# A change to a kernel

A Trainium2 kernel in Tile for eight cores. Each change is traced through the code before it is run; then its result is given, and at the end why.

## The inputs

From the reference program:

~~~python
D_MODEL = 1024
BATCH = 1
SEQ = 256
DEPTH = 2
HEAD_DIM = 64
N_HEADS = D_MODEL // HEAD_DIM
D_MIX = N_HEADS * HEAD_DIM
H_A = N_HEADS // 2
H_B = N_HEADS - H_A
H_C = N_HEADS // 2
H_D = N_HEADS - H_C
D_FF = 256 * ((8 * D_MODEL + 3 * 256 - 1) // (3 * 256))
FFN_RES_WEIGHT = 0.5
Q_BLOCK = 128
MOBA_BLOCK = 256
MOBA_TOPK = 3
MOBA_Q_BLOCK = 64
DILATED_BRANCHES = ((128, 1), (512, 4), (2048, 16))
ROPE_THETA = 10000.0
RMS_EPS = 1e-6
N_EVEN = (DEPTH + 1) // 2
N_ODD = DEPTH // 2
kernel_name = 'hybrid_sb_moba_fox_dilated_macaron'
_drawn_inputs = setup_float32
def setup_float32(seed: int = 0) -> dict:
    key = jax.random.key(0)
    ks = jax.random.split(key, 20)
    def normal(k, shape, scale):
        return jax.random.normal(k, shape, jnp.float32) * scale
    def gain(k, shape):
        return 1.0 + 0.02 * jax.random.normal(k, shape, jnp.float32)
    return {
        'x': normal(ks[0], (BATCH, SEQ, D_MODEL), 1.0),
        'norm_ffn1': gain(ks[1], (DEPTH, D_MODEL)),
        'ffn1_w_gate': normal(ks[2], (DEPTH, D_MODEL, D_FF), D_MODEL ** -0.5),
        'ffn1_w_up': normal(ks[3], (DEPTH, D_MODEL, D_FF), D_MODEL ** -0.5),
        'ffn1_w_down': normal(ks[4], (DEPTH, D_FF, D_MODEL), D_FF ** -0.5),
        'norm_mix': gain(ks[5], (DEPTH, D_MODEL)),
        'w_in_ab': normal(ks[6], (N_EVEN, D_MODEL, 3 * D_MIX), D_MODEL ** -0.5),
        'g_q_b': gain(ks[7], (N_EVEN, HEAD_DIM)),
        'g_k_b': gain(ks[8], (N_EVEN, HEAD_DIM)),
        'w_in_cd': normal(ks[9], (N_ODD, D_MODEL, 3 * D_MIX + H_C), D_MODEL ** -0.5),
        'b_f': normal(ks[10], (N_ODD, H_C), 0.1),
        'g_q_c': gain(ks[11], (N_ODD, HEAD_DIM)),
        'g_k_c': gain(ks[12], (N_ODD, HEAD_DIM)),
        'g_q_d': gain(ks[13], (N_ODD, HEAD_DIM)),
        'g_k_d': gain(ks[14], (N_ODD, HEAD_DIM)),
        'w_out': normal(ks[15], (DEPTH, D_MIX, D_MODEL), D_MIX ** -0.5),
        'norm_ffn2': gain(ks[16], (DEPTH, D_MODEL)),
        'ffn2_w_gate': normal(ks[17], (DEPTH, D_MODEL, D_FF), D_MODEL ** -0.5),
        'ffn2_w_up': normal(ks[18], (DEPTH, D_MODEL, D_FF), D_MODEL ** -0.5),
        'ffn2_w_down': normal(ks[19], (DEPTH, D_FF, D_MODEL), D_FF ** -0.5),
    }
def setup_float32(seed=0):
    import zlib
    import numpy as np
    out = dict(_drawn_inputs(seed))
    spreads = {}
    factors = {'norm_ffn1': 4.433,
     'norm_mix': 3.46,
     'g_q_b': 8.0,
     'g_k_b': 8.0,
     'b_f': 6.388,
     'g_q_c': 21.405,
     'g_k_c': 22.801,
     'g_q_d': 8.0,
     'g_k_d': 8.0,
     'norm_ffn2': 5.673}
    for name, (base, spread) in spreads.items():
        noise = np.random.default_rng([zlib.crc32(name.encode()), seed]).standard_normal(out[name].shape)
        drawn = base * np.exp(spread * noise) if base else spread * noise
        out[name] = __import__('jax').numpy.asarray(drawn.astype(out[name].dtype))
    for name, factor in factors.items():
        out[name] = (out[name] * factor).astype(out[name].dtype)
    return out
def setup_inputs():
    return {k: jnp.asarray(v).astype(jnp.bfloat16) for k, v in setup_float32(0).items()}
~~~

## The kernel

This version passes the check below.

~~~python
import numpy as np
import ml_dtypes
import concourse.bass as bass
from concourse import mybir
ALL = ("core_a", "core_b", "hbm")
BF = mybir.dt.bfloat16
F16 = mybir.dt.float16
F32 = mybir.dt.float32
ACT = mybir.ActivationFunctionType
ALU = mybir.AluOpType
AX = mybir.AxisListType
EPS = 1e-6
NEG = -1.0e30
HSC = 1.0 / 16.0
GROUPS = [list(range(8))]
def input_shard_spec():
    return {
        "ffn1_w_gate": (None, None, ALL),
        "ffn1_w_up": (None, None, ALL),
        "ffn1_w_down": (None, None, ALL),
        "ffn2_w_gate": (None, None, ALL),
        "ffn2_w_up": (None, None, ALL),
        "ffn2_w_down": (None, None, ALL),
        "norm_mix": (None, ALL),
        "norm_ffn2": (None, ALL),
        "w_out": (None, None, ALL),
        "b_f": (None, ALL),
    }
def _tables():
    i = np.arange(128)
    ident = np.eye(128)
    tri = (i[:, None] <= i[None, :]).astype(np.float64)
    causal = np.where(i[None, :] <= i[:, None], 0.0, NEG)
    strict = np.where(i[None, :] < i[:, None], 0.0, NEG)
    def mult(d):
        m = (d <= 128).astype(int) + ((d % 4 == 0) & (d <= 512)) + ((d % 16 == 0) & (d <= 2048))
        return np.where(d >= 0, m, 0)
    d_diag = i[:, None] - i[None, :]
    lm = [np.where(mult(d) > 0, np.log(np.maximum(mult(d), 1)), NEG) for d in (128 + d_diag, d_diag)]
    hi = [m.astype(ml_dtypes.bfloat16).astype(np.float64) for m in lm]
    lo = [np.where(m < -1.0, 0.0, m - h) for m, h in zip(lm, hi)]
    b = np.concatenate([ident, tri, causal, strict, hi[0], hi[1], lo[0], lo[1]], axis=1)
    inv = 1.0 / (10000.0 ** (np.arange(0, 64, 2, dtype=np.float32) / 64))
    ang = np.arange(256, dtype=np.float32)[:, None] * inv[None, :].astype(np.float32)
    cos, sin = np.cos(ang), np.sin(ang)
    cs = np.concatenate([cos, cos, -sin, sin], axis=1).reshape(2, 128, 128).transpose(1, 0, 2)
    return b.astype(ml_dtypes.bfloat16), np.ascontiguousarray(cs.astype(np.float32))
def kernel(tc, ins, outs):
    nc = tc.nc
    btab, cstab = _tables()
    btab_d = nc.inline_tensor(btab, name="btab")
    cs_d = nc.inline_tensor(cstab, name="cstab")
    x_in, out = ins["x"][0], outs[0][0]
    with tc.sbuf_pool(name="cst", bufs=1) as cst, tc.sbuf_pool(name="wp", bufs=3) as wp, \
            tc.sbuf_pool(name="wk", bufs=2) as wk, tc.psum_pool(name="pp", bufs=1) as pp:
        def T(shape, dt, name):
            return cst.tile(shape, dt, name=name)
        def W(shape, dt, name, bufs=2):
            return wk.tile(shape, dt, name=name, bufs=bufs)
        xg = [[T([128, 8, 128], F16, f"xg{i}_{h}") for h in range(2)] for i in range(5)]
        sg = [[T([128, 8, 1], F32, f"sg{i}_{h}") for h in range(2)] for i in range(5)]
        og = [[T([128, 8, 128], F16, f"og{i}_{h}") for h in range(2)] for i in range(2)]
        hg = [[[T([128, 8, 128], F16, f"hg{i}_{h}_{c}") for c in range(3)] for h in range(2)] for i in range(4)]
        yg = [T([128, 8, 128], BF, f"yg{h}") for h in range(2)]
        shared = [t[:] for grp in (xg, sg, og) for pair in grp for t in pair] + [t[:] for t in yg]
        shared += [t[:] for f in hg for pair in f for t in pair]
        nc.scalar.preload_act_table_set("exp_and_others")
        bt = T([128, 8, 128], BF, "bt")
        xr = wp.tile([128, 8, 384], BF, name="wdn")[:].rearrange("p a b -> p (a b)")[:, 0:2048].rearrange("p (h c) -> p h c", h=2)
        xo_r = T([128, 2, 128], BF, "xo_r")
        rows = T([8, 128], BF, "rows")
        rows2 = T([5, 128], BF, "rows2")
        grow = T([1, 385], BF, "grow")
        cs = T([128, 2, 128], F32, "cs")
        nc.scalar.dma_start(out=rows[:], in_=ins["norm_ffn1"][0].rearrange("(r c) -> r c", r=8))
        nc.sync.dma_start(out=xr[:, 0, :], in_=x_in[0:128, :])
        nc.scalar.dma_start(out=bt[:, 0, :], in_=btab_d[:, 0:128])
        nc.sync.dma_start(out=xr[:, 1, :], in_=x_in[128:256, :])
        pid = nc.sync.partition_id()
        nc.scalar.dma_start(out=rows2[1:3, :], in_=ins["norm_mix"][:, :])
        nc.scalar.dma_start(out=rows2[3:5, :], in_=ins["norm_ffn2"][:, :])
        ident = bt[:, 0, :]
        ones_r = T([1, 128], BF, "ones_r")
        nc.vector.memset(ones_r[:], 1.0)
        ones_c = T([128, 1], BF, "ones_c")
        nc.vector.memset(ones_c[:], 1.0 / 1024.0)
        ones_f = T([128, 128], F32, "ones_f")
        nc.vector.memset(ones_f[:], 1.0)
        one_t = T([128, 1], F32, "one_t")
        nc.vector.memset(one_t[:], 1.0)
        mhalf = T([128, 4], F32, "mhalf")
        nc.vector.memset(mhalf[:], -0.5)
        zer = T([128, 256], F32, "zer")
        nc.gpsimd.memset(zer[:], 0.0)
        nge = [T([128, (h + 1) * 128 + 1], F32, f"cum{h}") for h in range(2)]
        qk5 = [T([128, 5, 64], F32, f"qk5{h}") for h in range(2)]
        for h in range(2):
            nc.gpsimd.memset(qk5[h][:, 1, :], 0.0)
            nc.vector.memset(nge[h][:, (h + 1) * 128:(h + 1) * 128 + 1], 1.0)
        ss0 = [T([128, 1], F32, f"ss0_{h}") for h in range(2)]
        loads = []
        free = 15
        def load(out_ap, in_ap):
            ld = nc.sync.dma_start(out=out_ap, in_=in_ap)
            if len(loads) >= free:
                depth = 4
                tc.add_manual_dep(ld.ins, loads[-depth].ins.name,
                                  mybir.DependencyInfo(mybir.DependencyClass.Sync, mybir.DependencyReason.DATA),
                                  reason="pace weight loads")
            loads.append(ld)
        def load_ffn(nm, l):
            gf = wp.tile([128, 16 * 354 + 32], BF, name="wgu")
            g = gf[:, 0:16 * 354].rearrange("p (k s n) -> p k s n", k=8, s=2)
            if (nm, l) == ("ffn1", 1):
                for h in range(2):
                    nc.scalar.activation(g[:, 2 * h:2 * h + 2, :, 0:256], xr[:, h, :].rearrange("p (a b c) -> p a b c", a=2, b=2),
                                         ACT.Square, scale=1.0 / 32.0, accum_out=ss0[h][:])
            d = wp.tile([128, 8, 384], BF, name="wdn")
            nc.vector.memset(g[:, :, :, 352:354], 0.0)
            nc.vector.memset(gf[:, 16 * 354:], 0.0)
            srcs = [ins[f"{nm}_w_{s}"][l].rearrange("(r p) c -> p r c", p=128) for s in ("gate", "up")]
            for k in range(0, 8, 2):
                for s in range(2):
                    load(g[:, k:k + 2, s, 0:352], srcs[s][:, k:k + 2, :])
            dsrc = ins[f"{nm}_w_down"][l].rearrange("(r j) n -> j r n", j=352)
            dm = dsrc[0:336].rearrange("(p c) r n -> p r c n", c=3)
            dv = d[:].rearrange("p r (c n) -> p r c n", c=3)
            for k in range(0, 8, 2):
                load(dv[0:112, k:k + 2], dm[:, k:k + 2])
            load(dv[112:117], dsrc[336:351].rearrange("(p c) r n -> p r c n", c=3))
            load(dv[117:118, :, 0], dsrc[351:352])
            return gf, d
        def load_qkv(l):
            nm, nf = ("w_in_ab", 0) if l == 0 else ("w_in_cd", 1)
            w = cst.tile([128, 8, 384 + nf], BF, name=f"wq{l}")
            src = ins[nm][0].rearrange("(r p) c -> p r c", p=128)
            for t in range(3):
                for s in range(2):
                    col = pid * 64 + (t * 1024 + s * 512)
                    at = (2 * t + s) * 64 + (nf if t == 2 else 0)
                    load(w[:, :, at:at + 64], src[:, :, bass.ds(col, 64)])
            if nf:
                load(w[:, :, 256:257], src[:, :, bass.ds(pid + 3072, 1)])
            return w
        def load_out(l):
            w = cst.tile([128, 8, 128], BF, name=f"wo{l}")
            for s in range(2):
                load(w[s * 64:(s + 1) * 64], ins["w_out"][l][s * 512:(s + 1) * 512, :].rearrange("(r p) c -> p r c", p=64))
            return w
        NB = 5
        junk = pp.tile([128, 512], F32, name="junk", bufs=1)
        def bank(shape, dt):
            n = int(np.prod(shape[1:]))
            t = pp.tile([128, 512 if dt == F32 else 1024], dt, name="bank", bufs=NB)[0:shape[0], 0:n]
            return t.rearrange("p (a b) -> p a b", a=shape[1]) if len(shape) == 3 else t
        w_ffn = {}
        w_ffn[0] = load_ffn("ffn1", 0)
        wq, wo = {}, {}
        nc.sync.dma_start(out=rows2[0:1, :], in_=ins["norm_ffn1"][1:2, bass.ds(pid * 128, 128)])
        nc.sync.dma_start(out=xo_r[:], in_=x_in.rearrange("(h p) c -> p h c", h=2)[:, :, bass.ds(pid * 128, 128)])
        wq[0] = load_qkv(0)
        for n, nm in enumerate(("g_q_b", "g_k_b", "g_q_c", "g_q_d", "g_k_c", "g_k_d")):
            nc.sync.dma_start(out=grow[:, n * 64:(n + 1) * 64], in_=ins[nm][:, :])
        nc.sync.dma_start(out=grow[:, 384:385], in_=ins["b_f"][:, :])
        load(cs[:], cs_d[:, :, :])
        load(bt[:, 1:8, :], btab_d[:, 128:1024].rearrange("p (a c) -> p a c", a=7))
        wo[0] = load_out(0)
        w_ffn[1] = load_ffn("ffn2", 0)
        w_ffn[2] = load_ffn("ffn1", 1)
        wq[1] = load_qkv(1)
        wo[1] = load_out(1)
        class Engine:
            def __init__(self, key, eng):
                self.key, self.eng = key, eng
            def __getattr__(self, op):
                def call(out, *args, **kw):
                    n = int(np.prod(out.shape[1:]))
                    if self.key == "P":
                        us = n * (0.00205 if args[0].dtype == F32 else 0.00053)
                    elif self.key == "V":
                        if op == "reduce_max" or op == "reduce_sum":
                            n = int(np.prod(args[0].shape[1:]))
                        us = (66 + n * (2 if op == "tensor_tensor_scan" else 1)) / 960.0
                    elif self.key == "S":
                        us = 0.12 + n / 1200.0 + (0.1 if "accum_out" in kw else 0.0)
                    else:
                        us = 0.41 if n > 4 else 0.35 + 0.16 * n
                    if self.key == "P":
                        order.keep_warm()
                    order.use(self.key, us)
                    return getattr(self.eng, op)(out, *args, **kw)
                return call
        class Event:
            t = None
        class Order:
            def __init__(self):
                self.free, self.live, self.now, self.used, self.count, self.half = {}, [], 0.0, set(), 0, 0
            def use(self, key, us):
                self.free[key] = max(self.free.get(key, 0.0), self.now) + us
                self.used.add(key)
            def keep_warm(self):
                idle = self.now - self.free.get("P", self.now)
                if idle > 0.2:
                    for _ in range(min(int(idle * FILL / 0.06), 60)):
                        nc.tensor.matmul(junk[:, 0:128], ident, ident, start=True, stop=True)
                    self.free["P"] = self.now
            def done(self):
                return max([self.now] + [self.free[k] for k in self.used]) + (0.12 if self.used else 0.0)
            def start(self, gen, t=None, half=None):
                self.count += 1
                self.live.append([self.done() if t is None else t, self.half if half is None else half, self.count, gen, None, False])
            def set(self, ev, extra=0.0):
                ev.t = self.done() + extra
                return ev
            def pe(self, ev=None):
                return ("P", ev)
            def run(self):
                while self.live:
                    best = None
                    for e in self.live:
                        if e[4] is not None and e[4].t is None:
                            continue
                        t = max(e[0], e[4].t) if e[4] else e[0]
                        key = (max(t, self.free.get("P", 0.0)) if e[5] else t, e[1], e[2])
                        if best is None or key < best[0]:
                            best = (key, t, e)
                    _, t, e = best
                    self.now, self.used, self.half = t, set(), e[1]
                    try:
                        w = next(e[3])
                    except StopIteration:
                        self.live.remove(e)
                        continue
                    e[0] = self.done()
                    e[5] = isinstance(w, tuple)
                    e[4] = w[1] if e[5] else w
        order = Order()
        P, V, S, G = Engine("P", nc.tensor), Engine("V", nc.vector), Engine("S", nc.scalar), Engine("G", nc.gpsimd)
        LAT, FILL = 1.75, 0.75
        gains, gains2 = T([128, 8], F32, "gains"), T([128, 2, 5], F32, "gains2")
        identf = T([128, 128], F32, "identf")
        ident8 = T([128, 128], F32, "ident8")
        xt = [T([128, 8, 128], F16, f"xt{h}") for h in range(2)]
        ev_x, ev_rr0 = [Event(), Event()], [Event(), Event()]
        rr0 = [W([128, 128], F32, "rr") for _ in range(2)]
        xcur = [None, None]
        def first_gains():
            ps = bank([128, 8], BF)
            P.transpose(ps, rows[:], ident[0:8, 0:8])
            yield
            V.tensor_copy(gains[:], ps)
            V.tensor_copy(identf[:], ident)
        def later_gains():
            ps = bank([128, 5], BF)
            P.transpose(ps, rows2[:], ident[0:5, 0:5])
            yield
            V.tensor_copy(gains2[:, 0, :], ps)
            V.tensor_scalar(gains2[:, 1, :], ps, 0.5 / HSC, None, op0=ALU.mult)
            V.tensor_scalar(ident8[:], ident, 2.0 * HSC, None, op0=ALU.mult)
        def prepare(h):
            for q in range(2):
                ps = bank([128, 4, 128], BF)
                for k in range(4):
                    P.transpose(ps[:, k, :], xr[:, h, (q * 4 + k) * 128:(q * 4 + k + 1) * 128], ident)
                yield
                V.tensor_tensor(xt[h][:, q * 4:q * 4 + 4, :], ps,
                                gains[:, q * 4:q * 4 + 4].unsqueeze(2).to_broadcast([128, 4, 128]), op=ALU.mult)
                if q == 0:
                    V.tensor_scalar(ss0[h][:], ss0[h][:], EPS, None, op0=ALU.add)
            order.set(ev_x[h])
            yield
            yield from row_rstd(ss0[h][:], rr0[h], ev_rr0[h])
        trif = T([128, 128], F32, "trif")
        id16 = T([128, 128], F16, "id16")
        nid16 = T([128, 128], F16, "nid16")
        gb = T([128, 385], F32, "gb")
        CG, SG = {}, {}
        ev_own, ev_rope = [Event(), Event()], Event()
        def own_slice(h):
            ps = bank([128, 128], BF)
            P.transpose(ps, xo_r[:, h, :], ident)
            yield
            xcur[h] = T([128, 128], F32, f"x0_{h}")
            S.copy(xcur[h][:], ps)
            order.set(ev_own[h])
        def rope_tables():
            V.tensor_copy(id16[:], ident)
            V.tensor_scalar(nid16[:], ident, -1.0, None, op0=ALU.mult)
            gps = bank([128, 385], F32)
            P.matmul(gps, ones_r[:], grow[:], start=True, stop=True)
            yield
            S.copy(gb[:], gps)
            yield
            V.tensor_scalar(gb[:, 64:128], gb[:, 64:128], 8.0, None, op0=ALU.mult)
            V.tensor_scalar(gb[:, 256:384], gb[:, 256:384], 8.0, None, op0=ALU.mult)
            for l in range(2):
                g = gb[:, 0:128].rearrange("p (j d) -> p j d", j=2) if l == 0 else \
                    gb[:, 128:384].rearrange("p (j s d) -> p j s d", j=2, s=2)[:, :, 1, :]
                ga = g.rearrange("p j (a d) -> p j a d", a=2)
                for h in range(2):
                    yield
                    CG[l, h] = T([128, 2, 64], F32, f"cg{l}{h}")
                    SG[l, h] = T([128, 2, 64], F32, f"sg{l}{h}")
                    V.tensor_tensor(CG[l, h][:], g, cs[:, h, 0:64].unsqueeze(1).to_broadcast([128, 2, 64]), op=ALU.mult)
                    V.tensor_tensor(SG[l, h][:].rearrange("p j (a d) -> p j a d", a=2), ga[:, :, ::-1, :],
                                    cs[:, h, 64:128].rearrange("p (a d) -> p a d", a=2).unsqueeze(1).to_broadcast([128, 2, 2, 32]),
                                    op=ALU.mult)
            order.set(ev_rope)
            S.copy(trif[:], bt[:, 1, :])
        NX = 50
        ET = mybir.EngineType
        with tc.collective(replica_groups=GROUPS, shared_outs=shared, sems=NX) as cc, \
                tc.manual_schedule(engines={ET.PE, ET.Activation, ET.DVE, ET.Pool}):
            used = [0]
            def gather(dst, src, ev=None, pat="R p f -> S p R f"):
                sem = cc.sems[used[0]]
                used[0] += 1
                inc = cc.remote_dma_broadcast_einops(dst, src, remote_sem=sem, repeat=pat)
                cc.wait_inc(sem, inc, acquire=[dst])
                return order.set(ev or Event(), LAT)
            def power(ss, n, name):
                r = W([128, n], F32, name)
                G.tensor_tensor(r[:], ss, mhalf[:, 0:n], op=ALU.pow)
                return r
            def col_ss(sgt):
                ss = W([128, 1], F32, "ss")
                V.reduce_sum(ss[:], sgt[:].rearrange("p r c -> p (r c)"), axis=AX.X)
                return ss
            def row_rstd(ss, rr, ev):
                if isinstance(ss, tuple):
                    yield ss[1]
                    ss = col_ss(ss[0])[:]
                    yield
                pw = power(ss, 1, "pw")
                yield
                diag = W([128, 128], F32, "diag")
                V.tensor_scalar(diag[:], identf[:], pw[:], None, op0=ALU.mult)
                yield order.pe()
                ps = bank([128, 128], F32)
                P.matmul(ps, ones_f[:], diag[:], start=True, stop=True)
                yield
                S.copy(rr[:], ps)
                order.set(ev)
            def send_x(h, i, gcol, ps, c):
                xs = W([128, 128], F16, "xs", 4)
                sq = W([128, 128], BF, "sq")
                V.tensor_scalar(xs[:], ps, gains2[:, 0 if c == 1.0 else 1, gcol:gcol + 1], None, op0=ALU.mult)
                ev_x, ev_s = gather(xg[i][h][:], xs[:]), Event()
                S.activation(sq[:], ps, ACT.Square, scale=c)
                order.start(send_ss(h, i, sq, ps, c, ev_s))
                yield order.pe(ev_x)
                return ev_s
            def send_ss(h, i, sq, px, c, ev):
                yield
                ps = bank([128, 1], F32)
                P.matmul(ps, sq[:], ones_c[:], start=True, stop=True)
                yield
                sx = W([128, 1], F32, "sx", 4)
                V.tensor_scalar(sx[:], ps, EPS / 8.0, None, op0=ALU.add)
                gather(sg[i][h][:], sx[:], ev)
                xn = W([128, 128], F32, "xcur", 4)
                V.tensor_scalar(xn[:], px, c, None, op0=ALU.mult)
                xcur[h] = xn
            tables = {}
            def tail(h, f, c, gu, rr, ev_rr, ev_free, ev_h):
                yield ev_rr
                M = 118
                tu = W([128, 2, 128], F32, "tu", 5)
                th = W([128, 128], F32, "th", 5)
                if c == 2:
                    V.tensor_tensor(tu[0:M, 0, :], gu[0:M, 0, :], rr[0:M], op=ALU.mult)
                else:
                    V.tensor_tensor(tu[0:M], gu[0:M], rr[0:M].unsqueeze(1).to_broadcast([M, 2, 128]), op=ALU.mult)
                order.set(ev_free)
                if f == 3 and (h, c) == (0, 0):
                    yield tables["back"]
                yield
                S.activation(th[0:M], tu[0:M, 0, :], ACT.Tanh, scale=0.5)
                if c == 2:
                    V.tensor_tensor(tu[0:M, 1, :], gu[0:M, 1, :], rr[0:M], op=ALU.mult)
                    if (h, f) == (1, 2):
                        order.set(tables["tanh"])
                yield
                V.scalar_tensor_tensor(th[0:M], th[0:M], 1.0, tu[0:M, 0, :], op0=ALU.add, op1=ALU.mult)
                hs = W([128, 128], F16, "hs", 6)
                V.scalar_tensor_tensor(hs[0:M], th[0:M], 0.5 * HSC, tu[0:M, 1, :], op0=ALU.mult, op1=ALU.mult)
                gather(hg[f][h][c][0:M], hs[0:M], ev_h)
            def ffn(h, f, xt_ap, ss, last=False, kouter=False):
                rr, ev_rr = (rr0[h], ev_rr0[h]) if f == 0 else (W([128, 128], F32, "rr"), Event())
                ev_h, ev_free = [Event() for _ in range(3)], [Event() for _ in range(3)]
                wg, wd = w_ffn[f]
                gus = {}
                def mm(c, s, k, start, stop):
                    if c not in gus:
                        gus[c] = bank([128, 2, 128], F32)
                    P.matmul(gus[c][:, s, :], wg[:, (2 * k + s) * 354 + c:(2 * k + s) * 354 + c + 382:3], xt_ap[:, k, 0:128], start=start, stop=stop)
                def spawn(c):
                    order.start(tail(h, f, c, gus[c], rr, ev_rr, ev_free[c], ev_h[c]))
                if ss is not None:
                    order.start(row_rstd(ss, rr, ev_rr))
                if f == 0:
                    yield ev_x[h]
                if kouter:
                    for k in range(8):
                        for s in range(2):
                            for c in range(3):
                                mm(c, s, k, k == 0 and s == 0, k == 7 and s == 1)
                        yield
                        order.now = max(order.now, 5.7 + 1.1 * ((k + 1) // 2))
                    for c in range(3):
                        spawn(c)
                else:
                    for c in range(3):
                        for s in range(2):
                            for k in range(8):
                                mm(c, s, k, k == 0, k == 7)
                            if s == 1:
                                spawn(c)
                            yield order.pe()
                ps = pp.tile([128, 512], F32, name="y", bufs=2)[:, 0:128]
                if f == 0:
                    yield ev_own[h]
                P.matmul(ps, ident8[:], xcur[h][:], start=True, stop=False)
                for c in range(3):
                    yield order.pe(ev_h[c])
                    n = 118 if c == 0 else 117
                    for r in range(8):
                        wt, ht = wd[0:n, r, c * 128:(c + 1) * 128], hg[f][h][c][0:n, r, :]
                        if last:
                            wt, ht = ht, wt
                        P.matmul(ps, wt, ht, start=False, stop=(r == 7 and c == 2))
                yield
                return ps
            kT, qT, vv, nlf = {}, {}, {}, {}
            def head_scale(l, h, p4, sh, se, rs, ev_c, ev_rs):
                jk = W([128, 64], F32, "jk")
                for t in range(2):
                    S.activation(jk[:], p4[:, t, 1, :], ACT.Square, accum_out=sh[:, t:t + 1])
                yield
                if l == 0:
                    V.tensor_scalar(sh[:], sh[:], se[:], None, op0=ALU.add)
                    yield
                    G.tensor_tensor(rs[:], sh[:], mhalf[:, 0:2], op=ALU.pow)
                else:
                    yield tables["log"]
                    yield ev_c
                    rl = W([128, 4], F32, "rl")
                    S.activation(rl[:], sh[:], ACT.Ln, bias=se[:])
                    S.activation(rs[:], rl[:], ACT.Exp, scale=-0.5)
                order.set(ev_rs)
            def forget_gate(h, qs, rcol, ev_nl):
                fb = W([128, 1], F32, "fb")
                V.scalar_tensor_tensor(fb[:], qs[:, 256:257], rcol[:], gb[:, 384:385], op0=ALU.mult, op1=ALU.add)
                yield
                fa = W([128, 1], F32, "fa")
                S.activation(fa[:], fb[:], ACT.Abs)
                yield tables["log"]
                fe = W([128, 1], F32, "fe")
                S.activation(fe[:], fa[:], ACT.Exp, scale=-1.0)
                fl = W([128, 1], F32, "fl")
                S.activation(fl[:], fe[:], ACT.Ln, bias=one_t[:])
                fm = W([128, 1], F32, "fm")
                V.tensor_scalar(fm[:], fb[:], 0.0, None, op0=ALU.min)
                yield
                nl = T([128, 1], F32, f"nl{h}")
                V.tensor_tensor(nl[:], fl[:], fm[:], op=ALU.subtract)
                nlf[h] = nl
                order.set(ev_nl)
            def switch_table(name, after, ev):
                yield after
                nc.scalar.preload_act_table_set(name)
                order.use("S", 1.3)
                order.set(ev)
            def rotated(l, h, p5, m2, ev):
                G.tensor_tensor(m2[:].rearrange("p t (a d) -> p t a d", a=2), p5[:, :, 1, ::-1, :],
                                SG[l, h][:].rearrange("p t (a d) -> p t a d", a=2), op=ALU.mult)
                order.set(ev)
                yield
            def weights(h, l, s, z, ev_s, ops, done):
                nb = h + 1
                N = nb * 128
                zf = z.rearrange("p b k -> p (b k)")
                e = W([128, nb, 128], F16, f"pe{s}")
                ef = e[:].rearrange("p b k -> p (b k)")
                if l == 0 and s == 0:
                    th = W([128, N], F32, f"sth{h}", 1)
                    S.activation(th[:], zf, ACT.Tanh, scale=0.0625)
                    yield
                    V.tensor_scalar(th[:], th[:], -0.5, 0.5, op0=ALU.mult, op1=ALU.add)
                    cu = nge[h]
                    V.tensor_tensor_scan(cu[:, N - 1::-1], th[:, N - 1::-1], zer[:, 0:N], 1.0, op0=ALU.mult, op1=ALU.add)
                    V.scalar_tensor_tensor(ef, th[:], 1.0, cu[:, 1:N + 1], op0=ALU.subtract, op1=ALU.mult)
                    dg = nid16
                else:
                    nm = W([128, 1], F32, f"nm{s}")
                    V.reduce_max(nm[:], zf, axis=AX.X, negate=True)
                    yield
                    sm = W([128, 1], F32, f"sm{s}")
                    S.activation(ef, zf, ACT.Exp, bias=nm[:], accum_out=sm[:])
                    if (l, h, s) == (1, 1, 0):
                        order.set(tables["exp"])
                    yield
                    rc = W([128, 1], F32, f"rc{s}")
                    V.reciprocal(rc[:], sm[:])
                    dg = W([128, 128], F16, f"dg{s}")
                    V.tensor_scalar(dg[:], id16[:], rc[:], None, op0=ALU.mult)
                yield order.pe()
                pt = bank([128, nb, 128], F32)
                for b in range(nb):
                    P.matmul(pt[:, b, :], e[:, b, :], dg[:], start=(b == 0), stop=True, skip_group_check=True)
                yield
                pT = W([128, nb, 128], F16, f"pT{s}")
                (V.tensor_copy if s else S.copy)(pT[:], pt)
                yield order.pe()
                for b in range(nb):
                    P.matmul(ops[s * 64:s * 64 + 64, :], vv[l, b][:, s * 64:s * 64 + 64], pT[:, b, :], start=(b == 0), stop=(b == nb - 1))
                order.set(done)
            def column_rstd(sgt, ev_s, rcol, se, ev):
                yield ev_s
                ss = col_ss(sgt)
                V.tensor_scalar(se[:], ss[:], 64.0 * EPS, None, op0=ALU.mult)
                yield
                G.tensor_tensor(rcol[:], ss[:], mhalf[:, 0:1], op=ALU.pow)
                order.set(ev)
            def attention(h, l, xgt, sgt, ev_s):
                nf, nb = l, h + 1
                rcol, se, ev_rcol = W([128, 1], F32, "rcol"), W([128, 1], F32, "se"), Event()
                order.start(column_rstd(sgt, ev_s, rcol, se, ev_rcol))
                ps = bank([128, 384 + nf], F32)
                for k in range(8):
                    P.matmul(ps, xgt[:, k, 0:128], wq[l][:, k, :], start=(k == 0), stop=(k == 7))
                yield
                qs = W([128, 385], F32, f"qs{h}", 1)
                S.copy(qs[:, 0:384 + nf], ps)
                yield ev_rcol
                if l == 0:
                    yield ev_rope
                p4 = qs[:, 0:256].rearrange("p (t s d) -> p t s d", t=2, s=2)
                p5 = qs[:, 0:256].rearrange("p (t s a d) -> p t s a d", t=2, s=2, a=2)
                ns = 2 * l + 2
                sh, rs = W([128, ns], F32, f"sh{l}"), W([128, ns], F32, f"rs{l}")
                ev_c, ev_rs, ev_m2, ev_nl = Event(), Event(), Event(), Event()
                m1, m2 = W([128, 2, 2, 64], F32, "m1"), W([128, 2, 64], F32, "m2")
                q5 = qk5[h]
                order.start(head_scale(l, h, p4, sh, se, rs, ev_c, ev_rs))
                order.start(rotated(l, h, p5, m2, ev_m2))
                if l == 1:
                    sq2 = W([128, 2, 64], F32, "sq2")
                    V.tensor_tensor(sq2[:], p4[:, :, 0, :], p4[:, :, 0, :], op=ALU.mult)
                    V.reduce_sum(sh[:, 2:4], sq2[:], axis=AX.X)
                    order.set(ev_c)
                    order.start(forget_gate(h, qs, rcol, ev_nl))
                else:
                    V.tensor_scalar(q5[:, 0:4:3, :], p4[:, :, 0, :], rcol[:], None, op0=ALU.mult)
                V.tensor_tensor(m1[:, :, 1, :], p4[:, :, 1, :], CG[l, h][:], op=ALU.mult)
                if l == 1:
                    gcv = gb[:, 128:384].rearrange("p (t s d) -> p t s d", t=2, s=2)[:, :, 0, :]
                    V.tensor_tensor(m1[:, :, 0, :], p4[:, :, 0, :], gcv, op=ALU.mult)
                v = T([128, 128], F16, f"v{l}{h}")
                vv[l, h] = v
                V.tensor_scalar(v[:], qs[:, 256 + nf:384 + nf], rcol[:], None, op0=ALU.mult)
                yield ev_m2
                V.tensor_tensor(m1[:, :, 1, :], m1[:, :, 1, :], m2[:], op=ALU.add)
                yield ev_rs
                V.tensor_tensor(q5[:, 2:5:2, :], m1[:, :, 1, :], rs[:, 0:2].unsqueeze(2).to_broadcast([128, 2, 64]), op=ALU.mult)
                if l == 1:
                    V.tensor_tensor(q5[:, 0:4:3, :], m1[:, :, 0, :], rs[:, 2:4].unsqueeze(2).to_broadcast([128, 2, 64]), op=ALU.mult)
                yield order.pe()
                pt = bank([128, 3, 128], F32)
                q5f = q5[:].rearrange("p s d -> p (s d)")
                for n, at in enumerate((64, 192, 0)):
                    P.transpose(pt[:, n, :], q5f[:, at:at + 128], identf[:])
                yield
                qkT = W([128, 3, 128], F32, f"qkT{h}", 1)
                S.copy(qkT[:], pt)
                qT, kT[l, h] = (qkT[:, 2, :], qkT[:, 0, :]), qkT[:, 1, :]
                order.used.clear()
                z = [bank([128, nb, 128], F32) for _ in range(2)]
                first = [True, True]
                def mm(s, b, lhs, rhs):
                    P.matmul(z[s][:, b, :], lhs, rhs, start=first[s], stop=True, skip_group_check=True)
                    first[s] = False
                order_s = (0, 1) if l == 0 else (1, 0)
                for s in (1, 0):
                    if l == 1 and s == 1:
                        for b in range(nb):
                            m = 5 if b == h else 4
                            mm(s, b, ident, bt[:, m, :])
                            mm(s, b, ident, bt[:, m + 2, :])
                    else:
                        mm(s, h, ident, bt[:, 3 if l == 0 and s == 0 else 2, :])
                order.used.add("S")
                yield order.pe()
                ops = pp.tile([128, 512], F32, name="y", bufs=2)[:, 0:128]
                done = [Event(), Event()]
                for s in order_s:
                    if l == 1 and s == 0:
                        yield ev_nl
                        for j in range(nb):
                            for b in range(j, nb):
                                mm(0, b, nlf[j][:].to_broadcast([128, 128]), trif[:] if b == j else ones_f[:])
                    for b in range(nb):
                        mm(s, b, qT[s], kT[l, b])
                    order.start(weights(h, l, s, z[s], None, ops, done[s]))
                    yield order.pe()
                yield done[0]
                yield done[1]
                os_ = T([128, 128], F16, f"os{l}{h}")
                S.copy(os_[:], ops)
                yield order.pe(gather(og[l][h][:], os_[:]))
                ps = pp.tile([128, 512], F32, name="y", bufs=2)[:, 0:128]
                P.matmul(ps, identf[:], xcur[h][:], start=True, stop=False)
                for r in range(8):
                    P.matmul(ps, wo[l][:, r, :], og[l][h][:, r, :], start=False, stop=(r == 7))
                yield
                return ps
            def stream(h):
                Y = 0.5 / HSC
                ps = yield from ffn(h, 0, xt[h], None, kouter=(h == 0))
                ev = yield from send_x(h, 0, 1, ps, Y)
                for l in range(2):
                    if l == 1 and h == 0:
                        order.start(switch_table("natural_log_exp_and_others", tables["tanh"], tables["log"]))
                    ps = yield from attention(h, l, xg[3 * l][h], sg[3 * l][h], ev)
                    i = 3 * l + 1
                    ev = yield from send_x(h, i, 3 + l, ps, 1.0)
                    if l == 1:
                        if h == 0:
                            order.start(switch_table("exp_and_others", tables["exp"], tables["back"]))
                        order.start(token_major(h))
                    ps = yield from ffn(h, 2 * l + 1, xg[i][h], (sg[i][h], ev), last=(l == 1))
                    if l == 0:
                        ev = yield from send_x(h, 2, 0, ps, Y)
                        ps = yield from ffn(h, 2, xg[2][h], (sg[2][h], ev))
                        ev = yield from send_x(h, 3, 2, ps, Y)
                ys = T([128, 128], BF, f"ys{h}")
                S.mul(ys[:], ps, Y)
                gather(yg[h][:], ys[:])
                nc.sync.dma_start(out=out[h * 128:(h + 1) * 128, :].rearrange("p (r c) -> p r c", r=8), in_=yg[h][:])
            def token_major(h):
                ps = bank([128, 128], F32)
                P.transpose(ps, xcur[h][:], identf[:])
                yield
                xtok = T([128, 128], F32, f"xtok{h}")
                S.copy(xtok[:], ps)
                xcur[h] = xtok
            for n in ("tanh", "log", "exp", "back"):
                tables[n] = Event()
            order.start(first_gains(), 3.2, 0)
            order.start(prepare(0), 3.4, 0)
            order.start(prepare(1), 4.2, 1)
            order.start(later_gains(), 8.0, 1)
            def last_weights():
                w_ffn[3] = load_ffn("ffn2", 1)
                yield
            order.start(last_weights(), 20.0, 1)
            order.start(stream(0), 5.7, 0)
            order.start(stream(1), 9.2, 1)
            order.start(own_slice(0), 12.0, 0)
            order.start(own_slice(1), 13.0, 1)
            order.start(rope_tables(), 17.0, 1)
            order.run()
~~~

## The check

Each version is built for the chip and then run in the instruction-level simulator with its race detector on. The run must end, and the outputs must be finite and agree with the reference within bounds. A version can fail by a data race, a semaphore race, a deadlock, NaN or inf, wrong values, a read of memory that it has not written, or a refusal by the build. The simulator fills memory that was never written with NaN and refuses most reads of bytes that still belong to an earlier tile. Tile gives a tile its slot at its first write; tiles of one tag take their slots in the order in which the code first writes them, while other ready work may be reordered; a deadlock over slots is found when the kernel is built. The race detector takes semaphore waits and drains, with what follows from them, as order. Queue order serves between TensorE's matmuls and transposes, except in the row-tile case below; on another engine it does not order a compute instruction's write after an earlier compute instruction's read, whatever the distance. It also counts as data races, when nothing orders them, two engines on one PSUM bank and 32-partition quadrant, reads included; two matmuls from different row tiles of one tiling mode into one bank and quadrant; and two Pool instructions in which different Q7 cores both read or both write the same 16 partitions, the cores being counted from each operand's start partition. A wait on an engine's compute instruction covers its earlier compute instructions. Most reads of SBUF or PSUM bytes last written under another tensor's name are refused, padding included.

## Change 1, to the kernel above

~~~diff
--- before.py
+++ after.py
@@ -80,6 +80,8 @@
         nc.scalar.dma_start(out=rows2[1:3, :], in_=ins["norm_mix"][:, :])
         nc.scalar.dma_start(out=rows2[3:5, :], in_=ins["norm_ffn2"][:, :])
         ident = bt[:, 0, :]
+        warm = T([128, 128], BF, "warm")
+        nc.gpsimd.memset(warm[:], 0.0)
         ones_r = T([1, 128], BF, "ones_r")
         nc.vector.memset(ones_r[:], 1.0)
         ones_c = T([128, 1], BF, "ones_c")
@@ -98,38 +100,48 @@
             nc.gpsimd.memset(qk5[h][:, 1, :], 0.0)
             nc.vector.memset(nge[h][:, (h + 1) * 128:(h + 1) * 128 + 1], 1.0)
         ss0 = [T([128, 1], F32, f"ss0_{h}") for h in range(2)]
-        loads = []
-        free = 15
-        def load(out_ap, in_ap):
-            ld = nc.sync.dma_start(out=out_ap, in_=in_ap)
-            if len(loads) >= free:
-                depth = 4
-                tc.add_manual_dep(ld.ins, loads[-depth].ins.name,
-                                  mybir.DependencyInfo(mybir.DependencyClass.Sync, mybir.DependencyReason.DATA),
-                                  reason="pace weight loads")
-            loads.append(ld)
-        def load_ffn(nm, l):
+        todo, last = [], {}
+        def later(key, fn):
+            todo.append((key, fn))
+        def release(n):
+            for i in range(min(n, len(todo))):
+                ld = todo.pop(0)[1]()
+                if i == 0 and "P" in last:
+                    tc.add_manual_dep(ld.ins, last["P"].ins.name,
+                                      mybir.DependencyInfo(mybir.DependencyClass.Sync, mybir.DependencyReason.DATA),
+                                      reason="weight loads keep out of the way of the exchanges")
+        def need(key):
+            while any(k == key for k, _ in todo):
+                release(1)
+        def load(key, out_fn, in_ap):
+            later(key, lambda: nc.sync.dma_start(out=out_fn(), in_=in_ap))
+        def ffn_tiles(f):
             gf = wp.tile([128, 16 * 354 + 32], BF, name="wgu")
             g = gf[:, 0:16 * 354].rearrange("p (k s n) -> p k s n", k=8, s=2)
-            if (nm, l) == ("ffn1", 1):
+            if f == 2:
                 for h in range(2):
                     nc.scalar.activation(g[:, 2 * h:2 * h + 2, :, 0:256], xr[:, h, :].rearrange("p (a b c) -> p a b c", a=2, b=2),
                                          ACT.Square, scale=1.0 / 32.0, accum_out=ss0[h][:])
             d = wp.tile([128, 8, 384], BF, name="wdn")
             nc.vector.memset(g[:, :, :, 352:354], 0.0)
             nc.vector.memset(gf[:, 16 * 354:], 0.0)
+            w_ffn[f] = (gf, d, g, d[:].rearrange("p r (c n) -> p r c n", c=3))
+        def load_ffn(f):
+            nm, l = f"ffn{f % 2 + 1}", f // 2
             srcs = [ins[f"{nm}_w_{s}"][l].rearrange("(r p) c -> p r c", p=128) for s in ("gate", "up")]
             for k in range(0, 8, 2):
                 for s in range(2):
-                    load(g[:, k:k + 2, s, 0:352], srcs[s][:, k:k + 2, :])
+                    def gu_ap(k=k, s=s):
+                        if f not in w_ffn:
+                            ffn_tiles(f)
+                        return w_ffn[f][2][:, k:k + 2, s, 0:352]
+                    load(f"g{f}", gu_ap, srcs[s][:, k:k + 2, :])
             dsrc = ins[f"{nm}_w_down"][l].rearrange("(r j) n -> j r n", j=352)
             dm = dsrc[0:336].rearrange("(p c) r n -> p r c n", c=3)
-            dv = d[:].rearrange("p r (c n) -> p r c n", c=3)
             for k in range(0, 8, 2):
-                load(dv[0:112, k:k + 2], dm[:, k:k + 2])
-            load(dv[112:117], dsrc[336:351].rearrange("(p c) r n -> p r c n", c=3))
-            load(dv[117:118, :, 0], dsrc[351:352])
-            return gf, d
+                load(f"d{f}", lambda k=k: w_ffn[f][3][0:112, k:k + 2], dm[:, k:k + 2])
+            load(f"d{f}", lambda: w_ffn[f][3][112:117], dsrc[336:351].rearrange("(p c) r n -> p r c n", c=3))
+            load(f"d{f}", lambda: w_ffn[f][3][117:118, :, 0], dsrc[351:352])
         def load_qkv(l):
             nm, nf = ("w_in_ab", 0) if l == 0 else ("w_in_cd", 1)
             w = cst.tile([128, 8, 384 + nf], BF, name=f"wq{l}")
@@ -138,14 +150,14 @@
                 for s in range(2):
                     col = pid * 64 + (t * 1024 + s * 512)
                     at = (2 * t + s) * 64 + (nf if t == 2 else 0)
-                    load(w[:, :, at:at + 64], src[:, :, bass.ds(col, 64)])
+                    load(f"q{l}", lambda at=at: w[:, :, at:at + 64], src[:, :, bass.ds(col, 64)])
             if nf:
-                load(w[:, :, 256:257], src[:, :, bass.ds(pid + 3072, 1)])
+                load(f"q{l}", lambda: w[:, :, 256:257], src[:, :, bass.ds(pid + 3072, 1)])
             return w
         def load_out(l):
             w = cst.tile([128, 8, 128], BF, name=f"wo{l}")
             for s in range(2):
-                load(w[s * 64:(s + 1) * 64], ins["w_out"][l][s * 512:(s + 1) * 512, :].rearrange("(r p) c -> p r c", p=64))
+                load(f"o{l}", lambda s=s: w[s * 64:(s + 1) * 64], ins["w_out"][l][s * 512:(s + 1) * 512, :].rearrange("(r p) c -> p r c", p=64))
             return w
         NB = 5
         junk = pp.tile([128, 512], F32, name="junk", bufs=1)
@@ -154,21 +166,27 @@
             t = pp.tile([128, 512 if dt == F32 else 1024], dt, name="bank", bufs=NB)[0:shape[0], 0:n]
             return t.rearrange("p (a b) -> p a b", a=shape[1]) if len(shape) == 3 else t
         w_ffn = {}
-        w_ffn[0] = load_ffn("ffn1", 0)
+        for f in range(3):
+            ffn_tiles(f)
+        load_ffn(0)
         wq, wo = {}, {}
+        release(8)
         nc.sync.dma_start(out=rows2[0:1, :], in_=ins["norm_ffn1"][1:2, bass.ds(pid * 128, 128)])
         nc.sync.dma_start(out=xo_r[:], in_=x_in.rearrange("(h p) c -> p h c", h=2)[:, :, bass.ds(pid * 128, 128)])
+        release(6)
+        for n, nm in enumerate(("g_q_b", "g_k_b", "g_q_c", "g_q_d", "g_k_c", "g_k_d")):
+            nc.scalar.dma_start(out=grow[:, n * 64:(n + 1) * 64], in_=ins[nm][:, :])
+        nc.scalar.dma_start(out=grow[:, 384:385], in_=ins["b_f"][:, :])
+        nc.sync.dma_start(out=cs[:], in_=cs_d[:, :, :])
         wq[0] = load_qkv(0)
-        for n, nm in enumerate(("g_q_b", "g_k_b", "g_q_c", "g_q_d", "g_k_c", "g_k_d")):
-            nc.sync.dma_start(out=grow[:, n * 64:(n + 1) * 64], in_=ins[nm][:, :])
-        nc.sync.dma_start(out=grow[:, 384:385], in_=ins["b_f"][:, :])
-        load(cs[:], cs_d[:, :, :])
-        load(bt[:, 1:8, :], btab_d[:, 128:1024].rearrange("p (a c) -> p a c", a=7))
+        release(2)
+        load("bt", lambda: bt[:, 1:8, :], btab_d[:, 128:1024].rearrange("p (a c) -> p a c", a=7))
         wo[0] = load_out(0)
-        w_ffn[1] = load_ffn("ffn2", 0)
-        w_ffn[2] = load_ffn("ffn1", 1)
+        load_ffn(1)
+        load_ffn(2)
         wq[1] = load_qkv(1)
         wo[1] = load_out(1)
+        load_ffn(3)
         class Engine:
             def __init__(self, key, eng):
                 self.key, self.eng = key, eng
@@ -176,7 +194,7 @@
                 def call(out, *args, **kw):
                     n = int(np.prod(out.shape[1:]))
                     if self.key == "P":
-                        us = n * (0.00205 if args[0].dtype == F32 else 0.00053)
+                        us = n * (0.00105 if args[0].dtype == F32 else 0.00053)
                     elif self.key == "V":
                         if op == "reduce_max" or op == "reduce_sum":
                             n = int(np.prod(args[0].shape[1:]))
@@ -188,13 +206,14 @@
                     if self.key == "P":
                         order.keep_warm()
                     order.use(self.key, us)
-                    return getattr(self.eng, op)(out, *args, **kw)
+                    last[self.key] = getattr(self.eng, op)(out, *args, **kw)
+                    return last[self.key]
                 return call
         class Event:
             t = None
         class Order:
             def __init__(self):
-                self.free, self.live, self.now, self.used, self.count, self.half = {}, [], 0.0, set(), 0, 0
+                self.free, self.live, self.now, self.used, self.count, self.half = {"P": 0.6}, [], 0.0, set(), 0, 0
             def use(self, key, us):
                 self.free[key] = max(self.free.get(key, 0.0), self.now) + us
                 self.used.add(key)
@@ -202,7 +221,7 @@
                 idle = self.now - self.free.get("P", self.now)
                 if idle > 0.2:
                     for _ in range(min(int(idle * FILL / 0.06), 60)):
-                        nc.tensor.matmul(junk[:, 0:128], ident, ident, start=True, stop=True)
+                        nc.tensor.matmul(junk[:, 0:128], warm[:], warm[:], start=True, stop=True)
                     self.free["P"] = self.now
             def done(self):
                 return max([self.now] + [self.free[k] for k in self.used]) + (0.12 if self.used else 0.0)
@@ -241,6 +260,7 @@
         identf = T([128, 128], F32, "identf")
         ident8 = T([128, 128], F32, "ident8")
         xt = [T([128, 8, 128], F16, f"xt{h}") for h in range(2)]
+        ev_gains = Event()
         ev_x, ev_rr0 = [Event(), Event()], [Event(), Event()]
         rr0 = [W([128, 128], F32, "rr") for _ in range(2)]
         xcur = [None, None]
@@ -257,6 +277,7 @@
             V.tensor_copy(gains2[:, 0, :], ps)
             V.tensor_scalar(gains2[:, 1, :], ps, 0.5 / HSC, None, op0=ALU.mult)
             V.tensor_scalar(ident8[:], ident, 2.0 * HSC, None, op0=ALU.mult)
+            order.set(ev_gains)
         def prepare(h):
             for q in range(2):
                 ps = bank([128, 4, 128], BF)
@@ -306,6 +327,8 @@
                                     cs[:, h, 64:128].rearrange("p (a d) -> p a d", a=2).unsqueeze(1).to_broadcast([128, 2, 2, 32]),
                                     op=ALU.mult)
             order.set(ev_rope)
+            yield
+            need("bt")
             S.copy(trif[:], bt[:, 1, :])
         NX = 50
         ET = mybir.EngineType
@@ -346,6 +369,8 @@
                 sq = W([128, 128], BF, "sq")
                 V.tensor_scalar(xs[:], ps, gains2[:, 0 if c == 1.0 else 1, gcol:gcol + 1], None, op0=ALU.mult)
                 ev_x, ev_s = gather(xg[i][h][:], xs[:]), Event()
+                if i in (1, 2):
+                    release(2)
                 S.activation(sq[:], ps, ACT.Square, scale=c)
                 order.start(send_ss(h, i, sq, ps, c, ev_s))
                 yield order.pe(ev_x)
@@ -385,10 +410,13 @@
                 hs = W([128, 128], F16, "hs", 6)
                 V.scalar_tensor_tensor(hs[0:M], th[0:M], 0.5 * HSC, tu[0:M, 1, :], op0=ALU.mult, op1=ALU.mult)
                 gather(hg[f][h][c][0:M], hs[0:M], ev_h)
+                if c == 2:
+                    release(2 if f == 0 else 3)
             def ffn(h, f, xt_ap, ss, last=False, kouter=False):
                 rr, ev_rr = (rr0[h], ev_rr0[h]) if f == 0 else (W([128, 128], F32, "rr"), Event())
                 ev_h, ev_free = [Event() for _ in range(3)], [Event() for _ in range(3)]
-                wg, wd = w_ffn[f]
+                need(f"g{f}")
+                wg, wd = w_ffn[f][0:2]
                 gus = {}
                 def mm(c, s, k, start, stop):
                     if c not in gus:
@@ -420,9 +448,11 @@
                 ps = pp.tile([128, 512], F32, name="y", bufs=2)[:, 0:128]
                 if f == 0:
                     yield ev_own[h]
+                    yield ev_gains
                 P.matmul(ps, ident8[:], xcur[h][:], start=True, stop=False)
                 for c in range(3):
                     yield order.pe(ev_h[c])
+                    need(f"d{f}")
                     n = 118 if c == 0 else 117
                     for r in range(8):
                         wt, ht = wd[0:n, r, c * 128:(c + 1) * 128], hg[f][h][c][0:n, r, :]
@@ -510,7 +540,7 @@
                     P.matmul(pt[:, b, :], e[:, b, :], dg[:], start=(b == 0), stop=True, skip_group_check=True)
                 yield
                 pT = W([128, nb, 128], F16, f"pT{s}")
-                (V.tensor_copy if s else S.copy)(pT[:], pt)
+                S.copy(pT[:], pt)
                 yield order.pe()
                 for b in range(nb):
                     P.matmul(ops[s * 64:s * 64 + 64, :], vv[l, b][:, s * 64:s * 64 + 64], pT[:, b, :], start=(b == 0), stop=(b == nb - 1))
@@ -526,9 +556,12 @@
                 nf, nb = l, h + 1
                 rcol, se, ev_rcol = W([128, 1], F32, "rcol"), W([128, 1], F32, "se"), Event()
                 order.start(column_rstd(sgt, ev_s, rcol, se, ev_rcol))
+                need(f"q{l}")
                 ps = bank([128, 384 + nf], F32)
                 for k in range(8):
                     P.matmul(ps, xgt[:, k, 0:128], wq[l][:, k, :], start=(k == 0), stop=(k == 7))
+                    if k == 0 and h == 1:
+                        release(22 if l == 0 else 20)
                 yield
                 qs = W([128, 385], F32, f"qs{h}", 1)
                 S.copy(qs[:, 0:384 + nf], ps)
@@ -575,6 +608,7 @@
                 S.copy(qkT[:], pt)
                 qT, kT[l, h] = (qkT[:, 2, :], qkT[:, 0, :]), qkT[:, 1, :]
                 order.used.clear()
+                need("bt")
                 z = [bank([128, nb, 128], F32) for _ in range(2)]
                 first = [True, True]
                 def mm(s, b, lhs, rhs):
@@ -609,6 +643,7 @@
                 S.copy(os_[:], ops)
                 yield order.pe(gather(og[l][h][:], os_[:]))
                 ps = pp.tile([128, 512], F32, name="y", bufs=2)[:, 0:128]
+                need(f"o{l}")
                 P.matmul(ps, identf[:], xcur[h][:], start=True, stop=False)
                 for r in range(8):
                     P.matmul(ps, wo[l][:, r, :], og[l][h][:, r, :], start=False, stop=(r == 7))
@@ -649,11 +684,7 @@
             order.start(first_gains(), 3.2, 0)
             order.start(prepare(0), 3.4, 0)
             order.start(prepare(1), 4.2, 1)
-            order.start(later_gains(), 8.0, 1)
-            def last_weights():
-                w_ffn[3] = load_ffn("ffn2", 1)
-                yield
-            order.start(last_weights(), 20.0, 1)
+            order.start(later_gains(), 11.0, 1)
             order.start(stream(0), 5.7, 0)
             order.start(stream(1), 9.2, 1)
             order.start(own_slice(0), 12.0, 0)
~~~

### Trace

1. Hunks in order.
 - `warm` is a new [128,128] BF tile in `cst` (256 bytes per partition), set by Pool.
 - `load` becomes a queue `todo` drained by `release` and `need`. The old pacing dependency becomes one on `last["P"]`.
 - `ffn_tiles` allocates `wgu`/`wdn` tiles, apart from the loads.
 - `grow` loads move to the scalar queue and `cs` to a plain sync DMA.
 - The PE fp32 cost is halved and `free["P"]` starts at 0.6.
 - `keep_warm` reads `warm`.
 - `ev_gains` is added, and `later_gains` moves from 8.0 to 11.0.
 - `need`/`release` calls go into `rope_tables`, `send_x`, `tail`, `ffn` and `attention`.
 - The `pT` copy is always on ScalarE.
 - `last_weights` is removed.

2. `warm`. `nc.gpsimd.memset(warm[:], 0.0)` writes all 128x128 elements before any `keep_warm` call. The matmul reads SBUF BF twice and writes `junk[:, 0:128]`, one PSUM bank that only TensorE touches. At time 3.2 the idle time is 2.6, so int(2.6*0.75/0.06)=32 fillers are issued. Zeros are finite and `junk` is never read. Tile orders the read after the Pool write. Closed.

3. Closures. `load` binds `out_fn` and `in_ap` per call. `gu_ap(k=k, s=s)`, `lambda k=k`, `lambda at=at` and `lambda s=s` pin the loop values, while `f` and `w` are locals of their own call. Does `ffn(..., last=False)` hide the dictionary `last`? Only inside `ffn`; `release` and `call` resolve the outer one. Closed.

4. Queue count. `load_ffn(0)` queues 8 `g0` and 6 `d0`; `release(8)` and `release(6)` empty them. `load_qkv(0)` queues 6, and `release(2)` leaves 4. Then come `bt` 1, `o0` 2, f1 14, f2 14, `q1` 7, `o1` 2, f3 14: 58 remain in all.

 The two f=0 tails take 2 each, finishing `q0`: 54. `need("bt")` comes only after `release(22)`. `release(22)` in attention l=0, h=1 takes `bt` 1, `o0` 2, f1 14 and 5 of `g2`: 32. The two `send_x` i=1 calls take 4: 28. The f=1 tails take 6: 22. The i=2 sends take 4: 18. The f=2 tail of h=0 takes 3, leaving 1 of `o1` and the 14 of f3, and that of h=1 opens `g3`. `release(20)` empties the rest, as `min(n, len(todo))` bounds it. Another interleaving shifts this count, but `need` covers every reader.

5. Is any weight read before its load is issued? Gate/up: `need(f"g{f}")` opens `ffn`. Down: `need(f"d{f}")` stands before each c group. QKV: `need(f"q{l}")` stands before the matmuls. Output: `need(f"o{l}")` precedes the `wo` matmuls. Masks: `need("bt")` precedes `z`, and another precedes `S.copy(trif[:], ...)`. `trif` is read only at l=1, long after. The f=1 and f=2 tiles already exist; f=3 is made by `if f not in w_ffn`, and its `d3` loads queue behind `g3`. No unwritten read is found.

6. Slots of `wp`, bufs=3. `wdn` first writes are in order xr, d0, d1, d2, d3. d2 takes the slot of `xr`, whose last readers are the squares and the transposes of `prepare`; d2 is loaded far later. d3 takes d0's slot, whose readers are the f=0 down matmuls. `wgu`: f0, f1, f2 are first written at the top (memsets; the squares for f2), and f3 reuses f0's. Could the VectorE memset in `ffn_tiles(3)` wait for f=0 matmuls emitted later? `g3` needs 44 earlier releases, and h=1 must be past f=0 for the `release(22)`. Even through `need` alone, h=0 would have to reach f=3. So the f=0 readers come first. Closed.

7. The squares now write `g` of f=2 before any weight load. The `g2` DMAs overwrite those bytes, a write after write that Tile tracks. The pad columns 352:354 and the last 32 are memset. The largest index is 15*354+2+382, below 5696. `ss0` is written before `prepare` reads it. Closed.

8. The manual dependency. The `i == 0` load of a batch waits for an already emitted TensorE instruction, which rests only on earlier instructions. The other loads of the batch lack that pacing, but it is pacing alone; data order comes from the tiles. Loads at the top find no `"P"`. Can a load wait on a matmul that needs that load? `need` runs before the matmul is emitted, so `last["P"]` is older. No cycle.

9. `ev_gains`. The move to 11.0 means `ident8` could be written after its first use in the emission. `yield ev_gains` stands before `P.matmul(ps, ident8[:], ...)` for f=0 in both streams, and `gains2` is used only after that, in `send_x`. Set by `order.set(ev_gains)` at the end of `later_gains`. Closed.

10. `S.copy(pT[:], pt)`. ScalarE reads fp32 PSUM and writes fp16 SBUF, which is legal; the Trainium skill's page "ScalarE: Activation LUTs" puts copy in every table set, so the table switches do not harm it. The bank `pt` gets one reader, ordered after the PE write by Tile.

11. Queue moves. `grow` is written wholly (six slices of 64 plus column 384) before `rope_tables`; `cs` is issued before use too. `pid` is read on sync and still used only by sync DMAs.

12. Emission order. Halving the fp32 PE cost and moving `later_gains` reorder the manual engines. Could five `bank` slots deadlock? The cycle would need three `gus` of one half waiting for `rr`, two unfinished `z` of the other half, and the `row_rstd` matmul emitted between the masks and the last QK matmul. At f=0 it cannot arise: `prepare` makes `rr0` ahead, so late `gus` only stall. For f=1, `row_rstd` reaches its matmul after a 0.08 us reduce, a 0.5 us power and the diagonal, about 1.15 us after `ev_s`. The three `gus` take about 1.1 us each, so the second is then being filled. The other half's masks-to-last-QK window is about one microsecond. The coincidence is narrow; the printed lines do not force it, and they do not exclude it.

13. Space. `warm` adds 256 bytes; the large tiles come to about 198,000 of about 212,800 bytes, so the growth fits. PSUM stays at 1+5+2 banks.

14. Weighing. No race, unwritten read or illegal operand was found. The riskiest new access is the late write of `g3` over f0's slot, closed by the queue count that puts it after every f=0 matmul. The remaining doubt is a slot deadlock from the shifted emission order, possible but not shown. The forecast is a pass.

Verdict before the run: it passes the check (chance of passing: 75 in 100).

### Result

The version passed the check.

## Why change 1 passed

A near version read memory that it had not written, or went out of bounds:

~~~text
concourse.bass_interp.WorkerFailure: Worker process crashed during simulation: 1 (exit code 1), 2 (exit code 1), 3 (exit code 1), 4 (exit code 1), 5 (exit code 1), 6 (exit code 1), 7 (exit code 1), 8 (exit code 1)
Worker 1 raised RuntimeError: Attempt to read data for sbuf tensor ident8_244 (id: 89) accessed memory that's uninitialized
(The other workers' errors are in this exception's `raised`, and on stderr.)
~~~

From that version to this one:

~~~diff
--- before.py
+++ after.py
@@ -261,4 +261,5 @@
         ident8 = T([128, 128], F32, "ident8")
         xt = [T([128, 8, 128], F16, f"xt{h}") for h in range(2)]
+        ev_gains = Event()
         ev_x, ev_rr0 = [Event(), Event()], [Event(), Event()]
         rr0 = [W([128, 128], F32, "rr") for _ in range(2)]
@@ -277,4 +278,5 @@
             V.tensor_scalar(gains2[:, 1, :], ps, 0.5 / HSC, None, op0=ALU.mult)
             V.tensor_scalar(ident8[:], ident, 2.0 * HSC, None, op0=ALU.mult)
+            order.set(ev_gains)
         def prepare(h):
             for q in range(2):
@@ -447,4 +449,5 @@
                 if f == 0:
                     yield ev_own[h]
+                    yield ev_gains
                 P.matmul(ps, ident8[:], xcur[h][:], start=True, stop=False)
                 for c in range(3):
@@ -682,5 +685,5 @@
             order.start(prepare(0), 3.4, 0)
             order.start(prepare(1), 4.2, 1)
-            order.start(later_gains(), 12.5, 1)
+            order.start(later_gains(), 11.0, 1)
             order.start(stream(0), 5.7, 0)
             order.start(stream(1), 9.2, 1)
~~~

It holds because the f=0 read of `ident8` now waits, in emission order, for its writer. The order of the generators is set by a modelled clock, and Tile orders a read only after a write already emitted. The near version starts `later_gains` at 12.5, after `own_slice(0)` at 12.0, so there `stream(0)` could emit `P.matmul(ps, ident8[:], xcur[h][:], start=True, stop=False)` before `V.tensor_scalar(ident8[:], ident, 2.0 * HSC, ...)`. `yield ev_own[h]` does not prevent this: it concerns `own_slice`, another generator. `yield ev_gains` does, because `run` skips an entry whose event has `t is None`, and `order.set(ev_gains)` follows the write. The same event covers `gains2`, first used in `send_x` after that matmul.

The near version lacks the three `ev_gains` lines and starts `later_gains` at 12.5. Its message names `ident8_244`, "accessed memory that's uninitialized". The message gives only the tensor, but the seed matmul in `ffn` is the only printed read of `ident8`, and it runs first at f=0, so it is the reader. The near version differs in both event and time, so whether 11.0 alone would suffice was not run. By the modelled clock it would: `own_slice(0)` starts at 12.0, so its steps, and the `ev_own[0]` that the matmul awaits, come after those of `later_gains`. The deciding rule, that a read emitted before its writer gets no dependency on it, follows from the code's scheduler and the message. In the kernel before the change no event stood there; the 8.0 start protected it.

On a chip. No chip run of this version is shown, and a pass in the simulator leaves that open.

The trace in hindsight. Step 9 decided it: it named `ident8` and the waiting line. Its remark that 11.0 lets the write come after the first use is false by the modelled clock, since the matmul also waits for `own_slice(0)`, which starts at 12.0. Step 4's count stands: 28 minus 6 minus 4 is 18 and 18 minus 3 is 15. At 18 the remainder is 2 `q1`, 2 `o1` and 14 f3, so `g2` is already gone and the count holds for that interleaving.

Step 6's "`g3` needs 44 earlier releases" is right: 58 minus 14. Step 12 rested on rough sums of the code's modelled times; the pass settles its slot doubt for this emission order. Step 13's 198,000 bytes leave out the smaller tiles: the printed shapes and slot counts sum to about 211,000 of about 212,800 bytes, so `warm` fits, but with far less room than the step suggests.

To carry over. When a change moves the start time of a generator that writes a tile, check that every reader in another generator waits on an event set after that write, since here emission order decides which dependencies exist.
